# A change to a kernel

A Trainium2 kernel in raw Bass. Each change is traced through the code before it is run; then its result is given, and at the end why.

## The inputs

From the reference program:

~~~python
D_MODEL = 1024
BATCH = 1
SEQ = 256
DEPTH = 2
GRID_W = 64
NA_HEADS = 8
NA_HEAD_DIM = 64
NA_WIDTH = NA_HEADS * NA_HEAD_DIM
NA_WIN_R = 8
NA_WIN_C = 16
DA_HEADS = 4
DA_HEAD_DIM = 64
DA_V_DIM = 2 * DA_HEAD_DIM
DA_WIDTH = DA_HEADS * DA_V_DIM
MIX_WIDTH = NA_WIDTH + DA_WIDTH
IN_COLS = 4 * NA_WIDTH + 4 * DA_WIDTH
Q_BLOCK = 128
T5_BUCKETS = 32
T5_MAX_EXACT = 8
T5_MAX_DIST = 128
NORM_EPS = 1e-6
SUBLN_EPS = 1e-5
N_A_LAYERS = DEPTH // 2
N_B_LAYERS = DEPTH - N_A_LAYERS
POOL_WINDOWS = (2, 4, 8, 16)
N_POOL_GROUPS = len(POOL_WINDOWS)
POOL_GROUP = D_MODEL // N_POOL_GROUPS
HEAD_DIM = 128
N_HEADS = D_MODEL // HEAD_DIM
MOBA_BLOCK = 256
MOBA_TOPK = 3
Q_CHUNK = 64
D_FF = ((8 * D_MODEL // 3 + 255) // 256) * 256
ROPE_THETA = 10000.0
EPS = 1e-6
N_SUBLAYERS = 3
N_MOD = 3 * N_SUBLAYERS
MACARON_WEIGHT = 0.5
_drawn_inputs = setup_inputs
def setup_inputs(seed=0):
    out = dict(first_inputs(seed))
    for name, value in second_inputs(seed + 1).items():
        if name != "x":
            out[name + "_2"] = value
    return out
def setup_inputs(seed=0):
    import zlib
    import numpy as np
    out = dict(_drawn_inputs(seed))
    spreads = {}
    factors = {'norm_g': 5.13,
     'na_rpb': 4.675,
     'subln_g': 8.0,
     'final_g': 4.998,
     'kv_norm_2': 5.571,
     'k_norm_2': 8.0,
     'q_norm_2': 8.0}
    for name, (base, spread) in spreads.items():
        noise = np.random.default_rng([zlib.crc32(name.encode()), seed]).standard_normal(out[name].shape)
        drawn = base * np.exp(spread * noise) if base else spread * noise
        out[name] = __import__('jax').numpy.asarray(drawn.astype(out[name].dtype))
    for name, factor in factors.items():
        out[name] = (out[name] * factor).astype(out[name].dtype)
    return out
~~~

## The kernel

This version passes the check below. Parts that the changes do not touch are left out, as marked.

~~~python
import math
from contextlib import ExitStack
import numpy as np
import concourse.bass as bass
from concourse import mybir
ALU = mybir.AluOpType
ACT = mybir.ActivationFunctionType
AX = mybir.AxisListType
F32 = mybir.dt.float32
F32R = mybir.dt.float32r
P = 128
D = 1024
T = 256
NT = T // P
KC = D // P
DEPTH = 2
# ... lines 17 to 28 stand in the diff
NEG = -1e30
N_VEC = 20
FOLDS = ((0, 1), (2, 3, 4, 5), (6, 7), (8, 9, 10), (11, 12, 13), (14, 15, 16), (17, 18), (19,))
QUAD = 32
QUIET = (("pool", ("up", 0, 1)), ("kv", ("up", 1, 0)))
ADA_RING = 4
# ... lines 35 to 52 left out
IN_GROUPS = (("q", "b"), ("k", "b"), ("v", "b"), ("q", "a"), ("k", "a"), ("v", "a"), ("g", "b"), ("g", "a"))
class Signals:
    def __init__(self, ctx, nc, known):
        self.ctx, self.nc, self.known = ctx, nc, known
        self.sems, self.count, self.seen = {}, {}, {}
    def sem(self, kind):
        if kind not in self.sems:
            self.sems[kind] = self.ctx.enter_context(self.nc.semaphore(kind))
        return self.sems[kind]
    def inc(self, kind, *key):
        self.count[kind] = self.count.get(kind, 0) + 1
        assert (kind, key) not in self.seen, (kind, key)
        self.seen[kind, key] = self.count[kind]
        return self.sem(kind), 1
    def same(self, kind, key, other, other_key):
        self.seen[kind, key] = (other, self.seen[other, other_key])
    def at(self, kind, *key):
        assert not self.known or (kind, key) in self.known, (kind, key)
        value = self.known.get((kind, key), 1)
        if isinstance(value, tuple):
            kind, value = value
        return self.sem(kind), value
# ... lines 75 to 95 left out
        column_groups(("up", layer, i), ffn_in[layer, i],
                      [((g * GC, (g + 1) * GC), (DFF + g * GC, DFF + (g + 1) * GC)) for g in range(NG)])
        row_pairs(("down", layer, i), ffn_out[layer, i])
    for layer in range(DEPTH):
# ... lines 100 to 127 left out
def program(nc, known, x_in, w_in, w_out, ffn_in, ffn_out, pool_w, w_kv, w_q, w_o, ada_w, kv_ada_w,
# ... lines 129 to 134 left out
    HALF_SLOTS = KC // 2
# ... lines 136 to 138 left out
    for layer in range(DEPTH):
# ... lines 140 to 167 left out
        for layer in range(DEPTH):
# ... lines 169 to 174 left out
    with ExitStack() as ctx:
        S = Signals(ctx, nc, known.get("signals", {}))
        job_bank, acc_bank = Banks(known.get("jobs", {})), Banks(known.get("accs", {}))
        def sb(name, shape, dt=F32, where=None):
# ... lines 179 to 192 left out
        ident = sb("ident", [P, P])
# ... lines 194 to 200 left out
        stat = sb("stat", [P, 64])
# ... lines 202 to 209 left out
        ffn_act = hn[:, 1, :].rearrange("p (r t c) -> p r t c", r=2, t=NT)
        with ExitStack() as one:
            qT = {b: sb(f"q{b}T", [P, 4, T], where=one) for b in "ab"}
            kT = {b: sb(f"k{b}T", [P, 4, T], where=one) for b in "ab"}
            vv = {b: sb(f"v{b}", [P, NT, 512], where=one) for b in "ab"}
            gg = {b: sb(f"g{b}", [P, NT, 512], where=one) for b in "ab"}
            lg1 = sb("lg1", [P, 2, NT, T], where=one)
            pr1 = sb("pr1", [P, 4, NT, T], where=one)
            pT1 = sb("pT1", [P, 2, NT, T], where=one)
            bias1 = sb("bias1", [P, BIASES, NT, T], where=one)
# ... lines 220 to 243 left out
        raw_in = [ctx.enter_context(nc.semaphore(f"raw_in{i}")) for i in range(RAW)]
        ada_in = [ctx.enter_context(nc.semaphore(f"ada_in{i}")) for i in range(ADA_RING)]
        bias_in = [ctx.enter_context(nc.semaphore(f"bias_in{i}")) for i in range(BIASES)]
        x_in_sem = [ctx.enter_context(nc.semaphore(f"x_loaded{t}")) for t in range(NT)]
# ... lines 248 to 251 left out
        row_out = {name: ctx.enter_context(nc.semaphore(f"row_out{i}")) for i, name in enumerate(ROWS)}
        row_in = {name: ctx.enter_context(nc.semaphore(f"row_in{i}")) for i, name in enumerate((*ROWS, "final"))}
        stores = [name for steps in ROW_STORES.values() for name in steps.values()]
        half_in = ctx.enter_context(nc.semaphore("first_half_loaded"))
        first_in = ctx.enter_context(nc.semaphore("first_constants_loaded"))
        const_in = ctx.enter_context(nc.semaphore("constants_loaded"))
        late_in = ctx.enter_context(nc.semaphore("late_constants_loaded"))
        mask_in = ctx.enter_context(nc.semaphore("mask_loaded"))
        out_sem = ctx.enter_context(nc.semaphore("out_stored"))
        first_consts = [(ident[:], identity), (gcols[:], norm_cols)]
        consts = [(bcols[:], ada_b_cols),
# ... lines 263 to 268 stand in the diff
            return stat[:, i:i + n]
        NORMS = {"a0": (0, None), "a1": (1, None), "f00": (3, (0, 1)), "pool": (4, (3, 4)),
# ... lines 271 to 273 left out
        for layer in range(DEPTH):
# ... lines 275 to 306 left out
        def na_stat(h):
            return 4 + 4 * (h % 4)
# ... lines 309 to 315 left out
        def da_stat(h, m):
            return 20 + 4 * (2 * (h % 2) + m)
# ... lines 318 to 325 left out
            return mods[:, vecs[1], :], mods[:, vecs[0], :]
        PAIRS = ((0, 0), (1, 0), (1, 1))
# ... lines 328 to 334 stand in the diff
                parts = units[u]
                into = raw[:, u % RAW, :].rearrange("p (k n) -> p k n", k=parts[0].shape[1])
                at = 0
                if u == 0:
                    for k in range(0, 4, 2):
                        sp.dma_start(into[:, k:k + 2, :], parts[0][:, k:k + 2, :]).then_inc(
                            raw_in[0] if k else half_in, 16)
                for part in parts if u else ():
                    n = part.shape[2]
# ... lines 344 to 350 stand in the diff
                for j in ada_at(u - 1):
                    if j >= ADA_RING:
                        sp.wait_ge(*S.at("ada_used", j - ADA_RING))
                    part, pair = divmod(j, HALF_SLOTS)
                    w, col = vec_src[part // 2]
                    col += 512 * (part % 2)
                    rows = w[2 * pair * P:(2 * pair + 2) * P, col:col + 512].rearrange("(k p) n -> p k n", p=P)
                    sp.dma_start(ada_raw[:, j % ADA_RING], rows).then_inc(ada_in[j % ADA_RING], 16)
            assert ada_after[-1] <= NU - 3
            sp.wait_ge(*S.at("x_ready", "end", 0))
            sp.dma_start(out[0:P, :], x[:, 0, :]).then_inc(out_sem, 16)
            for c in range(2):
                cols = slice(c * 512, (c + 1) * 512)
                sp.wait_ge(*S.at("end_half_ready", c))
                sp.dma_start(out[P:2 * P, cols], x[:, 1, cols]).then_inc(out_sem, 16)
            sp.wait_ge(out_sem, 16 * 3)
# ... lines 367 to 371 left out
        def _(pool):
# ... lines 373 to 400 left out
            def rope_keys(g):
                pool.wait_ge(*S.at("kv_copied", g))
                pool.wait_ge(*S.at("trig_ready"))
                for t in range(NT):
                    src = qk[:, t, g * 512:(g + 1) * 512].rearrange("p (h d) -> p h d", d=DH)
# ... lines 406 to 492 left out
        def _(act):
# ... lines 494 to 518 left out
            def stage_second(name, t, scale, shift, part, kind="xT_done"):
# ... lines 520 to 522 left out
                for k in (2 * part, 2 * part + 1):
                    kk = 4 + k
                    block_ = bank(b)[:, k * P:(k + 1) * P]
                    ins = act.activation(block_, block_, ACT.Identity, scale=scale[:, kk:kk + 1],
                                         bias=shift[:, kk:kk + 1] if shift is not None else 0.0)
# ... lines 528 to 539 left out
            def norm(name, last, front=norm_front):
# ... lines 541 to 552 left out
                stat, scaled = front(name, 1)
# ... lines 554 to 557 left out
            def copy_pT(into, b, width, *key):
                act.wait_ge(*S.at("pT_done", *key))
                act.activation(into, bank(b)[:, 0:width], ACT.Copy).then_inc(*S.inc("pT_ready", *key))
            def row_store(name):
# ... lines 562 to 565 left out
                act.activation(mod_lines[:, i % 2, :], bank(job_bank["row", name])[0:KC, 0:P], ACT.Copy).then_inc(
                    *S.inc("row_copied", name))
                act.wait_ge(*S.at("row_copied", name))
                act.dma_start(row_of[name].rearrange("o (k p) -> (o k) p", p=P), mod_lines[:, i % 2, :]).then_inc(
                    row_out[name], 16)
# ... lines 571 to 587 stand in the diff
            act.activation(ccol[:, 1, 0:1], minus_half[:, 0:1], ACT.Exp).then_inc(*S.inc("tables_loaded"))
            def encoder_work(layer, s):
                for what, i in short_work(layer, s):
                    if what == "da_pT":
# ... lines 592 to 600 stand in the diff
                        if i:
                            act.wait_ge(*S.at("sub_squares", layer, i - 1))
                        act.activation(hn[:, :, 512 + i * P:512 + (i + 1) * P],
                                       bank(b)[:, 0:NT * P].rearrange("p (t c) -> p t c", t=NT), ACT.Copy)
# ... lines 605 to 608 left out
                    elif what == "yT":
                        for part in range(2):
                            stage_second(("y", layer), i, subc[:, layer, :], None, part, "yT_done")
                        high_part(("y", layer), i, 1, "yT_done")
                    elif what == "na_scores":
# ... lines 614 to 626 stand in the diff
                act.activation(w_hi[:, 0, 0:UNIT // 2], raw[:, 0, 0:UNIT // 2], ACT.Copy).then_inc(
                    *S.inc("first_hi_ready"))
                act.wait_ge(raw_in[0], 16)
                act.activation(w_hi[:, 0, UNIT // 2:UNIT], raw[:, 0, UNIT // 2:UNIT], ACT.Copy).then_inc(
# ... lines 631 to 642 left out
                for t in range(NT):
                    act.wait_ge(x_in_sem[t], 16)
                    act.activation(hn[:, t, :], x[:, t, :], ACT.Square, accum_out=st(t)).then_inc(
# ... lines 646 to 648 left out
            for layer in range(DEPTH):
# ... lines 650 to 654 left out
                if layer == 0:
# ... lines 656 to 658 left out
                    act.activation(lamt[:, :, 2:4], lamt[:, :, 0:2], ACT.Exp).then_inc(*S.inc("lambda_exp"))
                    load_bias(0)
                    load_bias(1)
                for s in range(32):
                    for g in range(8):
                        if s == group_end(g):
                            what, kind = IN_GROUPS[g]
# ... lines 666 to 669 left out
                            def evacuate(into, fn=ACT.Copy, at=0, scale=1.0):
                                if layer:
                                    return act.activation(into, ps[:, b:b + 2, :], fn, scale=scale)
                                for t in range(NT):
                                    ins = act.activation(into[:, t, :], bank(b + t), fn, scale=st(at + t))
                                return ins
                            if what in "qk":
                                if g:
# ... lines 678 to 684 stand in the diff
                    if column_fill(s):
                        fill(u0 + column_fill(s))
                if layer == DEPTH - 1:
                    act.dma_start(row[:], final_row.broadcast_to([P, D])).then_inc(row_in["final"], 16)
# ... lines 689 to 695 left out
            def final_front(name, t):
                def stat():
                    final_stat(name, t)
                def scaled():
                    act.wait_ge(*S.at("x_ready", "f00", t))
                    act.wait_ge(*S.at("rsqrt_ready", "f00", t))
                    act.activation(hn[:, t, :], hn[:, t, :], ACT.Copy, scale=st(2 + t)).then_inc(
# ... lines 703 to 715 left out
            def copy_kT(s):
                if s in K_T:
                    g = K_T[s]
                    for pair in range(2):
                        act.wait_ge(*S.at("kT_done", g, pair))
                        b = job_bank["kT", g, pair]
                        h0 = 4 * g + 2 * pair
                        act.activation(kvT[:, h0:h0 + 2, :].rearrange("p h c -> p (h c)"), bank(b), ACT.Copy).then_inc(
                            *S.inc("kT_ready", g, pair))
            def ffn(layer, i):
                name = ("up", layer, i)
                u0 = first[name]
                def high_act(g):
                    act.wait_ge(*S.at("actT_done", name, g))
                    b = job_bank["actT", name, g]
                    act.activation(a_hi[:, 2 * g:2 * g + 2, :].rearrange("p k c -> p (k c)"), bank(b),
                                   ACT.Copy).then_inc(*S.inc("a_hi_ready", name, g))
                for s in range(4 * NG):
                    for g in range(NG):
                        if s == group_end(g):
                            act.wait_ge(*S.at("acc_done", name, g, 1))
                            if g:
                                act.wait_ge(*S.at("act_ready", name, g - 1))
                            b = acc_bank[(*name, g)]
                            act.activation(ffn_tanh, ps[:, b:b + 2, 0:GC], ACT.Tanh, scale=0.5).then_inc(
# ... lines 741 to 746 stand in the diff
                        row_store(ROW_STORES[name][s])
                    if name == ("up", 0, 0) and s in (38, 42):
# ... lines 749 to 763 left out
            def pooled_high_half(t, half):
                b = job_bank["mix", t, half]
                act.wait_ge(*S.at("mix_done", t, half))
                act.activation(h_hi[:, 4 * half:4 * half + 4, t * P:(t + 1) * P],
                               bank(b).rearrange("p (k c) -> p k c", k=4), ACT.Copy).then_inc(
# ... lines 769 to 791 left out
            for s in range(16):
# ... lines 793 to 798 left out
                for g in [g for g in range(4) if group_end(g) == s]:
                    act.wait_ge(*S.at("acc_done", "kv", g, 1))
                    b = acc_bank["kv", g]
                    into = (qk if g < 2 else kvv)[:, :, (g % 2) * 512:(g % 2) * 512 + 512]
# ... lines 803 to 829 left out
            def mb_exps(t, c, heads=range(4)):
                rs = mb_stat(t, c)
# ... lines 832 to 885 left out
        def _(dve):
# ... lines 887 to 935 left out
            def ada(j):
# ... lines 937 to 939 left out
                for i in range(2):
# ... lines 941 to 945 left out
                    into = ada_acc[:] if k == KC - 1 else acc
# ... lines 947 to 991 left out
            def stage_first(name, t, scale, shift, kind="xT_done"):
                b = job_bank[kind, name, t, 0]
                dve.wait_ge(*S.at(kind, name, t, 0))
                both = bank(b).rearrange("p (k c) -> p k c", k=4)
# ... lines 996 to 1045 left out
            def first_norm():
# ... lines 1047 to 1070 left out
                dve.tensor_scalar(st(0, NT), st(0, NT), 1.0 / D, EPS, ALU.mult, ALU.add).then_inc(
                    *S.inc("mean_ready", "a0"))
                lows(4)
                dve.wait_ge(*S.at("rsqrt_ready", "a0"))
                dve.tensor_scalar(st(2, NT), st(0, NT), 0.5, None, ALU.mult).then_inc(*S.inc("half_root_ready"))
# ... lines 1076 to 1088 stand in the diff
                for layer in range(DEPTH):
                    link(dve.tensor_tensor(lamr[:, layer, 0:4:2, :], lamr[:, layer, 0:4:2, :],
                                           lamr[:, layer, 1:4:2, :], ALU.mult))
                for layer in range(DEPTH):
                    ins = dve.tensor_reduce(lamt[:, layer, 0:2], lamr[:, layer, 0:4:2, :], AX.X, ALU.add)
# ... lines 1094 to 1144 left out
            def encoder_work(layer, s):
                for what, h in short_work(layer, s):
                    if what == "ada_reduce":
                        reduce_vectors(h)
                    elif what == "qkT":
                        q_or_k, kind = IN_GROUPS[h]
                        into = (qT if q_or_k == "q" else kT)[kind]
# ... lines 1152 to 1160 stand in the diff
                            bias_wait(n)
                            if h:
# ... lines 1163 to 1169 stand in the diff
                        for m in range(2):
                            if h:
# ... lines 1172 to 1178 stand in the diff
                        dve.wait_ge(*S.at("exp_ready", "da", layer, h, 0))
                        dve.wait_ge(*S.at("exp_ready", "da", layer, h, 1))
                        link(dve.reciprocal(st(r1, 2), st(r1, 2)))
                        link(dve.scalar_tensor_tensor(out=st(r1, 2), in0=st(r1, 2), scalar=lamt[:, layer, 4:5],
                                                      in1=st(r0, 2), op0=ALU.mult, op1=ALU.mult))
# ... lines 1184 to 1187 left out
                        dve.reciprocal(st(52 + NT * h, NT), st(r0, NT)).then_inc(*S.inc("diff_ready", layer, h))
                    elif what == "na_out":
                        r = stat[:, na_stat(2 * h):na_stat(2 * h) + 8].rearrange("p (j c) -> p c j", c=4)[:, 0:NT, :]
                        dve.wait_ge(*S.at("exp_ready", "na", layer, 2 * h + 1))
                        link(dve.reciprocal(r, r))
                        dve.wait_ge(*S.at("out_done", "na", layer, h))
                        b = job_bank["out", "na", layer, h]
                        pair = hn[:, :, h * 2 * DH_NA:(h + 1) * 2 * DH_NA].rearrange("p t (j d) -> p t j d", j=2)
                        dve.tensor_tensor(pair, bank(b)[:, 0:NT * P].rearrange("p (t j d) -> p t j d", t=NT, j=2),
                                          r.unsqueeze(3).broadcast_to([P, NT, 2, DH_NA]), ALU.mult).then_inc(
# ... lines 1198 to 1257 left out
                dve.tensor_scalar(x[:, t, :], hn[:, t, :], st(t), None, ALU.mult).then_inc(*S.inc("x_ready", "f00", t))
            def ffn(layer, i):
# ... lines 1260 to 1297 left out
                fill(d + 2)
                low_act(NG - 1)
# ... lines 1300 to 1305 stand in the diff
            def gate01(t):
                dve.wait_ge(*S.at("acc_done", ("pool",), t))
                both = bank(acc_bank[("pool",), t], 2)
                dve.wait_ge(row_in["pool"], 16)
                dve.tensor_tensor(both, both, pool_gate, ALU.mult).then_inc(*S.inc("gated01", t))
            def add01(t):
                dve.wait_ge(*S.at("gated01", t))
                dve.tensor_tensor(x[:, t, :], bank(acc_bank[("pool",), t], 2), x[:, t, :], ALU.add).then_inc(
                    *S.inc("x_ready", "f01", t))
            def modulate_half(t, half):
# ... lines 1316 to 1322 left out
                dve.tensor_tensor(hn[:, t, c], hn[:, t, c], pool_rows[:, 1, c], ALU.add).then_inc(
# ... lines 1324 to 1361 left out
            def rope_views(t, c):
                src = bank(acc_bank["q", c] + t).rearrange("p (h d) -> p h d", d=DH)
# ... lines 1364 to 1422 left out
            def mb_logits(t, c, heads=range(4)):
                rs = mb_stat(t, c)
# ... lines 1425 to 1503 left out
        def _(pe):
            uses, last_job = [], {b: None for b in JOB_BANKS}
            def job(kind, key, freed):
                b = next(iter(last_job))
                before = last_job.pop(b)
                if before:
                    pe.wait_ge(*S.at(*before))
                last_job[b] = freed
                job_bank[(kind, *key)] = b
                return b
# ... lines 1514 to 1619 left out
            def transpose_half(name, t, half, event, waits=()):
                lhs_wait(waits)
                b = job(event, (name, t, half), ("h_lo_ready", name, t, half))
                src = {"f01": x_hat01, "a0": x}.get(name, hn)
# ... lines 1624 to 1653 left out
            def encoder_work(layer, s):
                for what, h in short_work(layer, s):
                    if what == "ada":
                        fold_sums(h)
                    elif what == "qkT":
                        pe.wait_ge(*S.at("qk_staged", layer, h))
                        for pair in range(2):
                            b = job("qkT", (layer, h, pair), ("qkT_half" if pair == 0 else "qkT_ready", layer, h))
                            for c in range(2):
                                for t in range(NT):
                                    col = (2 * pair + c) * P
# ... lines 1665 to 1710 stand in the diff
                        pe.wait_ge(*S.at("v_ready", layer, "b"))
                        pe.wait_ge(*S.at("pT_ready", *key))
                        b = job("out", key, ("sub_squares", layer, h))
                        for t in range(NT):
                            for c in range(NT):
                                ins = pe.matmul(bank(b)[:, t * P:(t + 1) * P], pT1[:, h % 2, c, t * P:(t + 1) * P],
# ... lines 1717 to 1727 left out
            for layer in range(DEPTH):
# ... lines 1729 to 1739 left out
                def freed(g):
                    what, kind = IN_GROUPS[g]
# ... lines 1742 to 1759 left out
            def keys_T(s):
                if s in K_T:
# ... lines 1762 to 1764 left out
                    for pair in range(2):
                        b = job("kT", (g, pair), ("kT_ready", g, pair))
                        for c in range(2):
                            for t in range(NT):
                                col = g * 512 + (2 * pair + c) * P
                                ins = pe.transpose(bank(b)[:, c * T + t * P:c * T + (t + 1) * P],
                                                   rot[:, t, col:col + P], ident[:])
                        ins.then_inc(*S.inc("kT_done", g, pair))
            def ffn(layer, i, norm_name, gate_vec, after_name):
                name, down = ("up", layer, i), ("down", layer, i)
                def actT(g):
                    pe.wait_ge(*S.at("act_ready", name, g))
# ... lines 1777 to 1784 stand in the diff
                    b = job("row", (row_name,), ("row_copied", row_name))
                    pe.transpose(bank(b)[0:KC, 0:P], mods[:, ROWS[row_name], :], ident[:]).then_inc(
# ... lines 1787 to 1915 left out
            del last_job[ADA_BANK]
            norm_T("f11", 0)
# ... lines 1918 to 1923 stand in the diff
    start = np.clip(c - WIN_C // 2, 0, GRID_W - WIN_C)
    dr = r[None, :] - r[:, None] + WIN_R - 1
    dc = c[None, :] - c[:, None] + WIN_C - 1
    inside = (c[None, :] >= start[:, None]) & (c[None, :] < start[:, None] + WIN_C)
    assert rows <= WIN_R
    return dr, np.clip(dc, 0, 2 * WIN_C - 2), inside
def t5_index():
    rel = np.arange(T)[None, :] - np.arange(T)[:, None]
    a = np.abs(rel)
    af = np.maximum(a, 1).astype(np.float32)
    large = 8 + (np.log(af / np.float32(8)) / np.float32(math.log(128 / 8)) * np.float32(8)).astype(np.int32)
    return np.where(rel > 0, 16, 0) + np.where(a < 8, a, np.minimum(large, 15))
# ... lines 1936 to 1944 left out
def kernel(**inputs):
    import concourse.bacc as bacc
    from concourse.bass_utils import run_bass_kernel_spmd
    def get(name):
        return np.ascontiguousarray(np.asarray(inputs[name]))
    def cols(a):
        return np.moveaxis(a.reshape(*a.shape[:-1], KC, P), -1, 0)
    def tiles(a):
# ... lines 1953 to 1958 stand in the diff
    lam = np.stack([get(f"lambda_{n}") for n in ("q1", "k1", "q2", "k2")], axis=1)
    arrays = {
        "x_in": get("x").reshape(T, D),
        "w_in": get("w_in"), "w_out": get("w_out"), "ffn_in": get("ffn_w_in_2"), "ffn_out": get("ffn_w_out_2"),
        "pool_w": get("pool_w_2"), "w_kv": get("w_kv_2"), "w_q": get("w_q_2"), "w_o": get("w_o_2"),
        "ada_w": get("ada_w_2"), "kv_ada_w": get("kv_ada_w_2"),
        "norm_cols": cols(np.concatenate([get("norm_g"), get("final_g")[None], get("norm_g_2").reshape(6, D),
# ... lines 1966 to 1973 stand in the diff
        "qk_rows": np.broadcast_to(np.stack([get("q_norm_2")[0], get("k_norm_2")]), (P, 2, DH)),
        "pool_cols": cols(get("pool_scale_2")[0]),
        "rope": tiles(np.stack([np.cos(angle), np.sin(angle)]).astype(f32).transpose(1, 0, 2).reshape(T, DH))
        .reshape(P, NT, 2, DH // 2),
        "causal": np.concatenate([np.where(np.arange(n)[None, :] <= np.arange(P)[:, None] + n - P, f32(0), f32(NEG))
# ... lines 1979 to 1993 left out
~~~

## The check

Each version is built for the chip and then run in the instruction-level simulator with its race detector on. The run must end, and the outputs must be finite and agree with the reference within bounds. A version can fail by a data race, a semaphore race, a deadlock, NaN or inf, wrong values, a read of memory that it has not written, or a refusal by the build. The simulator fills memory that was never written with NaN and refuses most reads of bytes that still belong to an earlier tile. The race detector takes semaphore waits and drains, with what follows from them, as order. Queue order serves between TensorE's matmuls and transposes, except in the row-tile case below; on another engine it does not order a compute instruction's write after an earlier compute instruction's read, whatever the distance. It also counts as data races, when nothing orders them, two engines on one PSUM bank and 32-partition quadrant, reads included; two matmuls from different row tiles of one tiling mode into one bank and quadrant; and two Pool instructions in which different Q7 cores both read or both write the same 16 partitions, the cores being counted from each operand's start partition. A wait on an engine's compute instruction covers its earlier compute instructions. Most reads of SBUF or PSUM bytes last written under another tensor's name are refused, padding included.

## Change 1, to the kernel above

~~~diff
--- before.py
+++ after.py
@@ -17,12 +17,15 @@
 HEADS_NA, DH_NA = 8, 64
 HEADS_DA, DV_DA = 4, 128
 GRID_W, WIN_R, WIN_C = 64, 8, 16
+GRID_R = T // GRID_W
+QB = 64
 DFF = 2816
 GC = 256
 NG = DFF // GC
 NH, DH = 8, 128
 UNIT = 2048
 LOW_PIECE = 512
+X_AWAY, X_BACK = 13, 25
 RAW, RING = 6, 4
 BIASES = 2
 EPS, SUB_EPS = 1e-6, 1e-5
@@ -263,6 +266,20 @@
                   (ccol[:, 0, :], c_cols), (subc[:], sub_cols), (poolc[:], pool_cols),
                   (lamr[:], lam_rows), (qk_norm[:], qk_rows), (trig[:], rope)]
         N_FIRST, N_CONST = 16 * len(first_consts), 16 * len(consts)
+        x_rows = nc.dram_tensor("x_rows", (T, D), F32, kind="Internal").ap()
+        x_away = ctx.enter_context(nc.semaphore("x_away"))
+        x_back = ctx.enter_context(nc.semaphore("x_back"))
+        def grid_rows(dram, t):
+            n = P // GRID_R
+            return dram.rearrange("(r c) d -> c r d", r=GRID_R)[t * n:(t + 1) * n]
+        def column_rows(to, t):
+            return to[:, t, :].rearrange("(c r) d -> c r d", r=GRID_R)
+        k_mix = kT["b"]
+        v_mix = qT["b"].rearrange("p k c -> p (k c)").rearrange("p (m c) -> p m c", m=2)
+        K_NEAR = [(kT["a"], 0), (k_mix, 0), (k_mix, P), (kT["a"], P)]
+        V_NEAR = [vv["a"][:, 0, :], v_mix[:, 0, :], v_mix[:, 1, :], vv["a"][:, 1, :]]
+        def near_bias(i):
+            return bias1[:, i % BIASES].rearrange("p t k -> p (t k)")[:, 0:NT * P].rearrange("p (t k) -> p t k", t=NT)
         def bank(b, n=1):
             return ps[:, b:b + n, :].rearrange("p b c -> p (b c)")
         def st(i, n=1):
@@ -328,7 +345,7 @@
         block = ctx.enter_context(nc.Block())
         @block.sync
         def _(sp):
-            sp.dma_start(x[:, 0, :], x_in[0:P, :]).then_inc(x_in_sem[0], 16)
+            sp.dma_start(column_rows(x, 0), grid_rows(x_in, 0)).then_inc(x_in_sem[0], 16)
             for u in range(NU):
                 if u >= RAW:
                     sp.wait_ge(*S.at("unit_used", u - RAW))
@@ -344,7 +361,7 @@
                     sp.dma_start(into[:, :, at:at + n], part).then_inc(raw_in[u % RAW], 16)
                     at += n
                 if u == 0:
-                    sp.dma_start(x[:, 1, :], x_in[P:2 * P, :]).then_inc(x_in_sem[1], 16)
+                    sp.dma_start(column_rows(x, 1), grid_rows(x_in, 1)).then_inc(x_in_sem[1], 16)
                 if u == 3:
                     for to, src in consts:
                         sp.dma_start(to, src).then_inc(const_in, 16)
@@ -571,17 +588,17 @@
             def row_load(name, into=row):
                 act.wait_ge(row_out[name], 16)
                 act.dma_start(into[:], row_of[name].broadcast_to([P, D])).then_inc(row_in[name], 16)
-            def exps(s, w, rs, *key):
+            def exps(s, w, rs, n, *key):
                 for t in range(NT):
-                    ins = act.activation(pr1[:, w, t, :], lg1[:, s, t, :], ACT.Exp, bias=st(rs + 2 + t), scale=-1.0,
+                    ins = act.activation(pr1[:, w, t, 0:n], lg1[:, s, t, 0:n], ACT.Exp, bias=st(rs + 2 + t), scale=-1.0,
                                          accum_out=st(rs + t))
                 ins.then_inc(*S.inc("exp_ready", *key))
             def load_bias(i):
                 if i >= len(heads_one):
                     return
                 layer, kind, h = heads_one[i]
-                act.dma_start(bias1[:, i % BIASES], na_bias[layer, h] if kind == "na" else t5_bias[h]).then_inc(
-                    bias_in[i % BIASES], 16)
+                into, src = (near_bias(i), na_bias[layer, h]) if kind == "na" else (bias1[:, i % BIASES], t5_bias[h])
+                act.dma_start(into, src).then_inc(bias_in[i % BIASES], 16)
             for into, src in first_consts:
                 act.dma_start(into, src).then_inc(first_in, 16)
             act.wait_ge(*S.at("minus_half_ready"))
@@ -592,9 +609,8 @@
                         key = ("da", layer, i)
                         copy_pT(pT1[:, i % 2].rearrange("p k q -> p (k q)"), job_bank[("pT", *key)], 512, *key)
                     elif what == "na_pT":
-                        for h in (2 * i, 2 * i + 1):
-                            key = ("na", layer, h)
-                            copy_pT(pT1[:, h % 2].rearrange("p k q -> p (k q)"), job_bank[("pT", *key)], 512, *key)
+                        key = ("na", layer, i)
+                        copy_pT(pT1[:, i % 2].rearrange("p k q -> p (k q)"), job_bank[("pT", *key)], 512, *key)
                     elif what == "da_out":
                         act.wait_ge(*S.at("out_done", "da", layer, i))
                         b = job_bank["out", "da", layer, i]
@@ -614,13 +630,13 @@
                         for h in (2 * i, 2 * i + 1):
                             act.wait_ge(*S.at("row_max_ready", "na", layer, h))
                             load_bias(heads_one.index((layer, "na", h)) + BIASES)
-                            exps(h % 2, h % 4, na_stat(h), "na", layer, h)
+                            exps(h % 2, h % 4, na_stat(h), P, "na", layer, h)
                     elif what == "da_scores":
                         for m in range(2):
                             act.wait_ge(*S.at("row_max_ready", "da", layer, i, m))
                             if m:
                                 load_bias(heads_one.index((layer, "da", i)) + BIASES)
-                            exps(m, 2 * (i % 2) + m, da_stat(i, m), "da", layer, i, m)
+                            exps(m, 2 * (i % 2) + m, da_stat(i, m), T, "da", layer, i, m)
             def first_norm():
                 scale, _ = norm_cols_of("a0")
                 act.wait_ge(half_in, 16)
@@ -678,7 +694,13 @@
                                     act.wait_ge(*S.at("qkT_done", layer, {1: 0, 3: 1, 4: 3}[g], 1))
                                 evacuate(qk_stage).then_inc(*S.inc("qk_staged", layer, g))
                             elif what == "v":
-                                evacuate(vv[kind][:]).then_inc(*S.inc("v_ready", layer, kind))
+                                ins = evacuate(vv[kind][:])
+                                if kind == "a":
+                                    for m, t, rows in ((0, 0, slice(0, P)), (1, 1, slice(0, P)), (0, 1, slice(0, 32)),
+                                                       (1, 0, slice(96, P))):
+                                        ins = act.activation(v_mix[rows, m, :], bank(b + t)[rows], ACT.Copy,
+                                                             scale=1.0 if layer else stat[rows, t:t + 1])
+                                ins.then_inc(*S.inc("v_ready", layer, kind))
                             else:
                                 evacuate(gg[kind][:], ACT.Tanh, 2, 0.5).then_inc(*S.inc("gate_tanh", layer, kind))
                     encoder_work(layer, s)
@@ -741,6 +763,14 @@
                                 *S.inc("tanh_ready", name, g))
                     if s in ACT_T:
                         high_act(ACT_T[s])
+                    if name == ("up", 0, 0) and s == X_AWAY:
+                        for t in range(NT):
+                            act.wait_ge(*S.at("x_ready", "f00", t))
+                            act.dma_start(grid_rows(x_rows, t), column_rows(x, t)).then_inc(x_away, 16)
+                    if name == ("up", 0, 0) and s == X_BACK:
+                        act.wait_ge(x_away, 16 * NT)
+                        for t in range(NT):
+                            act.dma_start(x[:, t, :], x_rows[t * P:(t + 1) * P, :]).then_inc(x_back, 16)
                     if name == ("up", 1, 0):
                         copy_kT(s + 16)
                     if s in ROW_STORES[name]:
@@ -1076,13 +1106,12 @@
                 fill(3)
             def bias_wait(i):
                 dve.wait_ge(bias_in[i % BIASES], 16 * (i // BIASES + 1))
-            def logits(s, rs, i, *key):
-                b = job_bank[("scores", *key)]
+            def logits(s, rs, bias, *key):
+                b, n = job_bank[("scores", *key)], bias.shape[-1]
                 dve.wait_ge(*S.at("scores_done", *key))
                 for t in range(NT):
-                    ins = dve.tensor_tensor_reduce(lg1[:, s, t, :], bank(b)[:, t * T:(t + 1) * T],
-                                                   bias1[:, i % BIASES, t, :], -1.0, 3.0e38, ALU.add, ALU.min,
-                                                   st(rs + 2 + t))
+                    ins = dve.tensor_tensor_reduce(lg1[:, s, t, 0:n], bank(b)[:, t * n:(t + 1) * n], bias[:, t, :], -1.0,
+                                                   3.0e38, ALU.add, ALU.min, st(rs + 2 + t))
                 ins.then_inc(*S.inc("row_max_ready", *key))
             def constants():
                 dve.wait_ge(const_in, N_CONST)
@@ -1152,9 +1181,14 @@
                         for pair in range(2):
                             dve.wait_ge(*S.at("qkT_done", layer, h, pair))
                             b = job_bank["qkT", layer, h, pair]
-                            dve.tensor_scalar(into[:, 2 * pair:2 * pair + 2, :].rearrange("p k c -> p (k c)"), bank(b),
-                                              DH_NA ** -0.5 if q_or_k == "q" else 1.0, None, ALU.mult).then_inc(
-                                *S.inc("qkT_half" if pair == 0 else "qkT_ready", layer, h))
+                            ins = dve.tensor_scalar(into[:, 2 * pair:2 * pair + 2, :].rearrange("p k c -> p (k c)"),
+                                                    bank(b), DH_NA ** -0.5 if q_or_k == "q" else 1.0, None, ALU.mult)
+                            if (q_or_k, kind) == ("k", "a"):
+                                mixed, both = k_mix[:, 2 * pair:2 * pair + 2, :], bank(b).rearrange("p (k c) -> p k c", k=2)
+                                for to, n, at in ((32, 192, 32), (0, 32, P), (P + 96, 32, 96)):
+                                    ins = dve.tensor_scalar(mixed[:, :, to:to + n], both[:, :, at:at + n], 1.0, None,
+                                                            ALU.mult)
+                            ins.then_inc(*S.inc("qkT_half" if pair == 0 else "qkT_ready", layer, h))
                     elif what == "na_scores":
                         for head in (2 * h, 2 * h + 1):
                             n = heads_one.index((layer, "na", head))
@@ -1163,7 +1197,7 @@
                                 dve.wait_ge(*S.at("exp_ready", "na", layer, head - 2))
                             else:
                                 dve.wait_ge(*S.at("exp_ready", "da", layer, HEADS_DA - 1, head))
-                            logits(head % 2, na_stat(head), n, "na", layer, head)
+                            logits(head % 2, na_stat(head), near_bias(n), "na", layer, head)
                     elif what == "da_scores":
                         n = heads_one.index((layer, "da", h))
                         bias_wait(n)
@@ -1172,7 +1206,7 @@
                                 dve.wait_ge(*S.at("exp_ready", "da", layer, h - 1, m))
                             elif layer:
                                 dve.wait_ge(*S.at("exp_ready", "na", layer - 1, HEADS_NA - 2 + m))
-                            logits(m, da_stat(h, m), n, "da", layer, h, m)
+                            logits(m, da_stat(h, m), bias1[:, n % BIASES], "da", layer, h, m)
                     elif what == "diff":
                         w = 2 * (h % 2)
                         r0, r1 = da_stat(h, 0), da_stat(h, 1)
@@ -1300,6 +1334,7 @@
                 fill(d + NG - 1)
             norm("f00", first["up", 0, 0] - 1, final_update)
             ffn(0, 0)
+            dve.wait_ge(x_back, 16 * NT)
             update = add_update(("down", 0, 0), "pool", ("down", 0, 0))
             assert vec_end[4] <= first["down", 0, 0] + 6 and vec_end[7] <= first["pool"] - 1
             u = first["pool"]
@@ -1665,46 +1700,65 @@
                                     ins = pe.transpose(bank(b)[:, c * T + t * P:c * T + (t + 1) * P],
                                                        qk_stage[:, t, col:col + P], ident[:])
                             ins.then_inc(*S.inc("qkT_done", layer, h, pair))
-                    elif what in ("na_scores", "da_scores"):
-                        kind = "a" if what == "na_scores" else "b"
+                    elif what == "da_scores":
                         if h == 0:
-                            pe.wait_ge(*S.at("qkT_ready", layer, 4 if kind == "a" else 1))
-                        keys = [("na", layer, 2 * h + j) if kind == "a" else ("da", layer, h, j) for j in range(2)]
+                            pe.wait_ge(*S.at("qkT_ready", layer, 1))
+                        keys = [("da", layer, h, j) for j in range(2)]
                         b = [job("scores", key, ("row_max_ready", *key)) for key in keys]
                         for t in range(NT):
                             for j in range(2):
                                 rows = slice(j * DH_NA, (j + 1) * DH_NA)
                                 ins = pe.matmul(bank(b[j])[:, t * T:(t + 1) * T],
-                                                qT[kind][rows, h, t * P:(t + 1) * P], kT[kind][rows, h, :],
+                                                qT["b"][rows, h, t * P:(t + 1) * P], kT["b"][rows, h, :],
                                                 start=True, stop=True)
                                 if t == NT - 1:
                                     ins.then_inc(*S.inc("scores_done", *keys[j]))
-                    elif what in ("na_pT", "da_pT"):
-                        for i in range(2 if what == "na_pT" else 1):
-                            if what == "na_pT":
-                                key, w = ("na", layer, 2 * h + i), (2 * h + i) % 4
-                                pe.wait_ge(*S.at("exp_ready", *key))
-                            else:
-                                key, w = ("da", layer, h), 2 * (h % 2)
-                                pe.wait_ge(*S.at("diff_ready", layer, h))
-                            b = job("pT", key, ("pT_ready", *key))
+                    elif what == "na_scores":
+                        if h % 2 == 0:
+                            pe.wait_ge(*S.at("qkT_ready" if h else "qkT_half", layer, 4))
+                        keys = [("na", layer, 2 * h + j) for j in range(2)]
+                        b = [job("scores", key, ("row_max_ready", *key)) for key in keys]
+                        for t in range(NT):
+                            for e in range(2):
+                                keys_of, at = K_NEAR[2 * t + e]
+                                for j in range(2):
+                                    rows = slice(j * DH_NA, (j + 1) * DH_NA)
+                                    ins = pe.matmul(bank(b[j])[e * QB:(e + 1) * QB, t * P:(t + 1) * P],
+                                                    qT["a"][rows, h, t * P + e * QB:t * P + (e + 1) * QB],
+                                                    keys_of[rows, h, at:at + P], start=True, stop=True)
+                                    if t == NT - 1 and e:
+                                        ins.then_inc(*S.inc("scores_done", *keys[j]))
+                    elif what == "da_pT":
+                        key, w = ("da", layer, h), 2 * (h % 2)
+                        pe.wait_ge(*S.at("diff_ready", layer, h))
+                        b = job("pT", key, ("pT_ready", *key))
+                        for t in range(NT):
+                            for c in range(NT):
+                                ins = pe.transpose(bank(b)[:, c * T + t * P:c * T + (t + 1) * P],
+                                                   pr1[:, w, t, c * P:(c + 1) * P], ident[:])
+                        ins.then_inc(*S.inc("pT_done", *key))
+                    elif what == "na_pT":
+                        key = ("na", layer, h)
+                        b = job("pT", key, ("pT_ready", *key))
+                        for j in range(2):
+                            pe.wait_ge(*S.at("exp_ready", "na", layer, 2 * h + j))
                             for t in range(NT):
-                                for c in range(NT):
-                                    ins = pe.transpose(bank(b)[:, c * T + t * P:c * T + (t + 1) * P],
-                                                       pr1[:, w, t, c * P:(c + 1) * P], ident[:])
-                            ins.then_inc(*S.inc("pT_done", *key))
+                                ins = pe.transpose(bank(b)[:, j * T + t * P:j * T + (t + 1) * P],
+                                                   pr1[:, (2 * h + j) % 4, t, 0:P], ident[:])
+                        ins.then_inc(*S.inc("pT_done", *key))
                     elif what == "na_out":
                         pe.wait_ge(*S.at("v_ready", layer, "a"))
                         b = job("out", ("na", layer, h), ("y_ready", "na", layer, h))
+                        pe.wait_ge(*S.at("pT_ready", "na", layer, h))
                         for j in range(2):
                             head = 2 * h + j
-                            pe.wait_ge(*S.at("pT_ready", "na", layer, head))
                             for t in range(NT):
                                 at = t * P + j * DH_NA
-                                for c in range(NT):
-                                    ins = pe.matmul(bank(b)[:, at:at + DH_NA], pT1[:, j, c, t * P:(t + 1) * P],
-                                                    vv["a"][:, c, head * DH_NA:(head + 1) * DH_NA], start=(c == 0),
-                                                    stop=(c == NT - 1))
+                                for e in range(2):
+                                    ins = pe.matmul(bank(b)[e * QB:(e + 1) * QB, at:at + DH_NA],
+                                                    pT1[:, h % 2, j, t * P + e * QB:t * P + (e + 1) * QB],
+                                                    V_NEAR[2 * t + e][:, head * DH_NA:(head + 1) * DH_NA], start=True,
+                                                    stop=True)
                         ins.then_inc(*S.inc("out_done", "na", layer, h))
                     elif what == "da_out":
                         key = ("da", layer, h)
@@ -1777,8 +1831,13 @@
                     b = job("actT", (name, g), ("a_lo_ready", name, g))
                     for t in range(NT):
                         for c in range(2):
-                            ins = pe.transpose(bank(b)[:, c * T + t * P:c * T + (t + 1) * P],
-                                               ffn_act[:, g % 2, t, c * P:(c + 1) * P], ident[:])
+                            into, turn = bank(b)[:, c * T + t * P:c * T + (t + 1) * P], ident[:]
+                            if name == ("up", 0, 0):
+                                n = P // GRID_R
+                                by_row = bank(b)[:, c * T:(c + 1) * T].rearrange("p (r q) -> p r q", r=GRID_R)
+                                into = by_row[:, :, t * n:(t + 1) * n]
+                                turn = ident.rearrange("p (c r) -> p r c", r=GRID_R)
+                            ins = pe.transpose(into, ffn_act[:, g % 2, t, c * P:(c + 1) * P], turn)
                     ins.then_inc(*S.inc("actT_done", name, g))
                 def turn_row(row_name):
                     pe.wait_ge(*S.at("mod_ready", ROWS[row_name]))
@@ -1918,6 +1977,12 @@
             o_half(3, 1)
             ffn(1, 1, "f11", 19, "end")
         return {"signals": S.seen, "jobs": job_bank.given, "accs": acc_bank.given}
+def by_columns():
+    c, r = np.divmod(np.arange(T), GRID_R)
+    return r * GRID_W + c
+def slot_keys():
+    s = np.arange(P)
+    return np.stack([s, s + P * (s < 32), s + P * (s < 96), s + P])
 def dense_bias_index():
     rows = T // GRID_W
     r, c = np.divmod(np.arange(T), GRID_W)
@@ -1953,6 +2018,9 @@
         return np.moveaxis(a.reshape(*a.shape[:-2], NT, P, a.shape[-1]), -3, -2)
     dr, dc, inside = dense_bias_index()
     f32 = np.float32
+    order, slots = by_columns(), slot_keys()
+    near = (order[:, None], order[slots[np.arange(T) // QB]])
+    assert inside[near].sum() == inside.sum()
     ada_b = get("ada_b_2").reshape(DEPTH, 9, D)
     inv = (10000.0 ** (-np.arange(0, DH, 2, dtype=np.float64) / DH)).astype(f32)
     angle = (np.arange(T, dtype=f32)[:, None] * inv[None, :]).astype(np.float64)
@@ -1966,8 +2034,8 @@
                                           get("kv_norm_2")[None]])),
         "ada_b_cols": cols(np.concatenate([ada_b[0], get("kv_ada_b_2").reshape(2, D), ada_b[1]])),
         "c_cols": cols(get("c_2")[0]),
-        "na_bias": tiles(np.where(inside, get("na_rpb")[:, :, dr, dc], f32(NEG)).astype(f32)),
-        "t5_bias": tiles(np.moveaxis(get("t5_table")[t5_index()], -1, 0)),
+        "na_bias": tiles(np.where(inside[near], get("na_rpb")[:, :, dr[near], dc[near]], f32(NEG)).astype(f32)),
+        "t5_bias": tiles(np.moveaxis(get("t5_table")[t5_index()[order[:, None], order[None, :]]], -1, 0)),
         "lam_rows": np.broadcast_to(lam, (P, *lam.shape)),
         "sub_cols": np.concatenate([np.ones((P, DEPTH, 4), f32),
                                     np.broadcast_to(get("subln_g").T[:, :, None], (P, DEPTH, 4))], axis=2),
~~~

### Trace

1. Hunks in order.
- Constants: `GRID_R` = 4, `QB` = 64, `X_AWAY, X_BACK = 13, 25`.
- Setup: DRAM `x_rows`, semaphores `x_away` and `x_back`, views `grid_rows`/`column_rows`, `k_mix` over `kT["b"]`, `v_mix` over `qT["b"]`, tables `K_NEAR`/`V_NEAR`, `near_bias` over `bias1`.
- SP: both `x` loads permute tokens to column order.
- ACT: `exps` width n, `load_bias` target, one `copy_pT` per head pair, four extra writes to `v_mix`, DMAs `x`→`x_rows`→`x`.
- DVE: `logits` width, three extra writes to `k_mix`, a wait on `x_back`.
- PE: near scores in 64-row blocks, one pT bank per pair, near `na_out`, permuted `actT` transposes.
- Host: `by_columns`, `slot_keys`, both biases reindexed.

2. Token order. `by_columns` gives position s → row s%4, column s//4. `grid_rows(x_in, 0)` is `(r c) d -> c r d` with c in 0..31, so partition 4c+r receives row 64r+c. For t=1, c is 32..63. Position 128+4·0+1 gets token 64+32 = 96, and `by_columns` at 129 gives c=32, r=1, also 96. The loaded order equals the host's order.

3. The DMA's SBUF view: does `to[:, t, :].rearrange("(c r) d -> c r d", r=GRID_R)` address the right partitions? It is [4 rows, 32], [1 row, 4], [1, 1024]; dim 1 steps whole partitions. The Trainium skill's DMA page warns that such a non-leading dim builds and runs but mis-addresses on chip, since the partition comes from dim 0 only. These two dims are uniform and fold to [row, 128], [1, 1024], unlike the page's `(k p) f -> p k f`. Whether the builder folds them is not printed, nor whether the simulator takes the flat reading. This stays the largest open risk: unfolded and read by dim 0 only, it would leave three partitions in four of `x` unwritten.

4. Slot coverage. Column starts are clip(c-8, 0, 48). Block 0 (columns 0..15) needs 0..22 and holds keys 0..127, columns 0..31. Block 1 (16..31) needs 8..38 and holds keys 32..159, columns 8..39. Block 2 (32..47) needs 24..54 and holds 96..223, columns 24..55. Block 3 needs 40..63 and holds 32..63. The host assertion on `inside[near].sum()` therefore holds, and softmax loses nothing.

5. `k_mix` against the slots. The triples `(32,192,32), (0,32,P), (P+96,32,96)` write columns 32..223, 0..31 from keys 128..159, and 224..255 from keys 96..127. Row 1 of `slot_keys` is 128..159 then 32..127; row 2 is 128..223 then 96..127. Both match `(k_mix, 0)` and `(k_mix, P)`. The three ranges are disjoint, so no DVE write meets another. The final `ins` carries the increment, covering all four instructions.

6. `v_mix`. [P, 4, 256] flattens to 1024, then [P, 2, 512]. m=0 copies tile 0, then partitions 0..31 from tile 1; m=1 copies tile 1, then 96..127 from tile 0. This matches rows 1 and 2. Layer 0's scale `stat[rows, t:t+1]` equals `st(at + t)` with at=0. Partition starts 0 and 96 with 32 rows are quadrant-aligned. Does the narrow write overlap the earlier full one on ACT? Yes: a write after a write, with the other half's write between. The check denies queue order to a write after an earlier read; this is not one, and ACT is a strict FIFO. A small doubt remains.

7. Reuse of `qT["b"]` and `kT["b"]`. Readers are PE's da scores; new writers are DVE at `qkT` group 4 and ACT at the v "a" evacuation, group 5. DVE waits `qkT_done` layer 4 and ACT waits on group 5's accumulation, both PE events. They cover da score 3 if PE issues it earlier; `short_work`'s lines are left out. da scores need only group 1, while na head 0 already waits `exp_ready` of da head 3, so the queue visibly runs da before na. In layer 1, `qkT` group 0 rewrites `qT["b"]` after PE transposes that follow layer 0's `na_out`, and PE order covers those reads. Both views keep the original tensor names.

8. na scores. For h=0 the wait is `qkT_half` group 4, which covers chunks 0 and 1; h=2 waits `qkT_ready`, covering 2 and 3. Earlier DVE work includes `qT["a"]`. Matmul: K=64 on rows 64j, M=64, output partitions 64e. Bank b[j] receives row tile j only, so the two row tiles never share a bank. Column tiles differ by e. With t=1, e=1: `qT["a"][.., 192:256]` against `kT["a"][.., 128:256]` into columns 128..255. `logits` with n=128 reads `t*n`, the same columns. The last matmul of each j increments.

9. Bias. `near_bias` is the first 256 elements of the slot as [P,2,128]; the host array is [.., P, 2, 128]. Slot reuse still waits `row_max_ready`. `t5_bias` is reindexed by `order` on both axes.

10. pT and output. One bank holds 2·256 columns for the pair; exp waits precede each head's transposes, and `pr1` is read only in 0:P, which `exps` wrote. ACT's `copy_pT(pT1[:, i % 2])` makes k=j and q=query. `na_out` for t=1, e=0, j=1 reads queries 128..191 of head 2h+1 and `V_NEAR[2]`, slot row 2. K=128, M=64, `start=True` and `stop=True`, so no accumulation crosses a cleared zero region. Writing pT1 slot i%2 follows `pT_done` i, after `na_out` i-2 on PE. The visible producer and consumers of the new pair keys agree.

11. `actT`. `out = in.T @ identity`, per the Trainium skill's TensorE page. `turn` column (r,c) is identity column 4c+r, and `into` is [P,4,32] at r·64 + 32t + c. Output column 64r+32t+c takes input row 4c+r: natural order. t=0 and t=1 fill disjoint columns of all 256. fp32 output at a stride is legal. Whether the transpose builder insists on a two-dimensional identity is not printed.

12. Residual. At s=13 ACT waits `x_ready f00`, then stores x in natural rows; at s=25 it waits 32 on `x_away`, the full count of both DMAs, and loads rows back. DVE waits 32 on `x_back` before `add_update(("down", 0, 0), ...)`. Full counts make the shared semaphores safe. Earlier readers of `x` for f00's statistics lie behind `rsqrt_ready` and the up matmuls, which ACT's earlier `acc_done` waits cover. f00 transposes take `hn`, not `x`. Down products and x are both in natural order from then on, which the pool windows, rope and causal mask need.

13. Weighing. Arithmetic, slots, PSUM tiles and counts all close. The riskiest new access is the partition-split SBUF view of the `x` DMAs; its uniform `(c r)` split names exactly the 128 rows, though lowering is unseen. Next come the ACT overlap in `v_mix` and the unseen schedule of da scores. No certain fault was found; the forecast is a pass, with moderate doubt.

Verdict before the run: it passes the check (chance of passing: 66 in 100).

### Result

The version was refused by the build.

~~~text
AssertionError: Cannot rearrange SBTensorHandle or PSumTensorHandle across different partitions
  line 2057, in build: return nc, program(nc, known, **args, out=out)
  line 346, in program: @block.sync
  line 348, in _: sp.dma_start(column_rows(x, 0), grid_rows(x_in, 0)).then_inc(x_in_sem[0], 16)
  line 276, in column_rows: return to[:, t, :].rearrange("(c r) d -> c r d", r=GRID_R)
~~~

## Trying a fix

Step 3 found this place and left it open: the call `column_rows(x, 0)` fails at `to[:, t, :].rearrange("(c r) d -> c r d", r=GRID_R)`, because the builder refuses a `rearrange` that splits the partition dimension of an SBTensorHandle. The store and reload views share it, so every permutation must move off SBUF.

~~~diff
--- before.py
+++ after.py
@@ -270,9 +270,6 @@
         x_away = ctx.enter_context(nc.semaphore("x_away"))
         x_back = ctx.enter_context(nc.semaphore("x_back"))
-        def grid_rows(dram, t):
-            n = P // GRID_R
-            return dram.rearrange("(r c) d -> c r d", r=GRID_R)[t * n:(t + 1) * n]
-        def column_rows(to, t):
-            return to[:, t, :].rearrange("(c r) d -> c r d", r=GRID_R)
+        def grid_row(dram, r):
+            return dram.rearrange("(c r) d -> r c d", r=GRID_R)[r]
         k_mix = kT["b"]
         v_mix = qT["b"].rearrange("p k c -> p (k c)").rearrange("p (m c) -> p m c", m=2)
@@ -346,5 +343,5 @@
         @block.sync
         def _(sp):
-            sp.dma_start(column_rows(x, 0), grid_rows(x_in, 0)).then_inc(x_in_sem[0], 16)
+            sp.dma_start(x[:, 0, :], x_in[0:P, :]).then_inc(x_in_sem[0], 16)
             for u in range(NU):
                 if u >= RAW:
@@ -362,5 +359,5 @@
                     at += n
                 if u == 0:
-                    sp.dma_start(column_rows(x, 1), grid_rows(x_in, 1)).then_inc(x_in_sem[1], 16)
+                    sp.dma_start(x[:, 1, :], x_in[P:2 * P, :]).then_inc(x_in_sem[1], 16)
                 if u == 3:
                     for to, src in consts:
@@ -767,9 +764,10 @@
                         for t in range(NT):
                             act.wait_ge(*S.at("x_ready", "f00", t))
-                            act.dma_start(grid_rows(x_rows, t), column_rows(x, t)).then_inc(x_away, 16)
+                            act.dma_start(x_rows[t * P:(t + 1) * P, :], x[:, t, :]).then_inc(x_away, 16)
                     if name == ("up", 0, 0) and s == X_BACK:
                         act.wait_ge(x_away, 16 * NT)
-                        for t in range(NT):
-                            act.dma_start(x[:, t, :], x_rows[t * P:(t + 1) * P, :]).then_inc(x_back, 16)
+                        for r in range(GRID_R):
+                            t, p0 = divmod(r * GRID_W, P)
+                            act.dma_start(x[p0:p0 + GRID_W, t, :], grid_row(x_rows, r)).then_inc(x_back, 16)
                     if name == ("up", 1, 0):
                         copy_kT(s + 16)
@@ -1335,5 +1333,5 @@
             norm("f00", first["up", 0, 0] - 1, final_update)
             ffn(0, 0)
-            dve.wait_ge(x_back, 16 * NT)
+            dve.wait_ge(x_back, 16 * GRID_R)
             update = add_update(("down", 0, 0), "pool", ("down", 0, 0))
             assert vec_end[4] <= first["down", 0, 0] + 6 and vec_end[7] <= first["pool"] - 1
@@ -2027,5 +2025,5 @@
     lam = np.stack([get(f"lambda_{n}") for n in ("q1", "k1", "q2", "k2")], axis=1)
     arrays = {
-        "x_in": get("x").reshape(T, D),
+        "x_in": get("x").reshape(T, D)[order],
         "w_in": get("w_in"), "w_out": get("w_out"), "ffn_in": get("ffn_w_in_2"), "ffn_out": get("ffn_w_out_2"),
         "pool_w": get("pool_w_2"), "w_kv": get("w_kv_2"), "w_q": get("w_q_2"), "w_o": get("w_o_2"),
~~~

The host lays `x_in` out by `order`, as it already does the biases, so both loads are plain and keep their counts of 16. The store is plain too; each of four reloads gathers DRAM rows 4c+r into 64 adjacent partitions, and DVE waits for 64. No partition dimension is split. Open risks are the permuted identity in the `actT` transposes, the overlapping `v_mix` writes and unprinted uses of `x_in`. A pass is somewhat likelier than not. Chance of passing: 66 in 100.

The patched version failed with a data race.

~~~text
RaceCondition: Single-core race (core 0)
WRITE(qbT) without proper synchronization with prior op WRITE(qbT) which is Activation instruction #83, but this WRITE is only synchronized with Activation instructions through #69.
Prior Instruction I-1548 : ACT Activation out=[dt.float32@qbT_set:[[1024, 128], [1, 512]]] in=[dt.float32@ps_set+1024:[[4096, 128], [1, 512]], 0, dt.float32@stat_set:[[64, 128], [1, 1]], 0] func=ActivationFunctionType.Copy 
Current Instruction I-1550 : ACT Activation out=[dt.float32@qbT_set:[[1024, 32], [1, 512]]] in=[dt.float32@ps_set+1536:[[4096, 32], [1, 512]], 0, dt.float32@stat_set+1:[[64, 32], [1, 1]], 0] func=ActivationFunctionType.Copy 
~~~

### A second try, on top of the first

The first fault is gone: the build went through, and a race that it hid now shows, the doubt left in step 6. In `v_mix`, instruction I-1548 writes all 128 partitions of slot row 0 from tile 0, and I-1550 writes partitions 0..31 of the same 512 columns from tile 1. Both are ACT instructions, and the message says that I-1550 is ordered after ACT only through #69, while the earlier write is #83. Being queued second does not order the overlapping write. Slot row 1 has the same overlap at partitions 96..127. The repair has to supply either a wait, an explicit drain or disjoint writes; cutting the full copies so that each partition is written once needs no new semaphore. The three `k_mix` ranges are already disjoint.

~~~diff
--- before.py
+++ after.py
@@ -694,5 +694,6 @@
                                 ins = evacuate(vv[kind][:])
                                 if kind == "a":
-                                    for m, t, rows in ((0, 0, slice(0, P)), (1, 1, slice(0, P)), (0, 1, slice(0, 32)),
+                                    for m, t, rows in ((0, 1, slice(0, 32)), (0, 0, slice(32, 64)), (0, 0, slice(64, P)),
+                                                       (1, 1, slice(0, 64)), (1, 1, slice(64, 96)),
                                                        (1, 0, slice(96, P))):
                                         ins = act.activation(v_mix[rows, m, :], bank(b + t)[rows], ACT.Copy,
~~~

Six pieces now write the two slot rows: 0..31, 32..63 and 64..127 for row 0, then 0..63, 64..95 and 96..127 for row 1. They are disjoint, cover every partition, and keep input and output on the same partitions. The last still raises `v_ready` for all. Starts at 32 and 64 are quadrant-aligned. The remaining risk lies in later parts the run had not reached, such as the residual reload and the permuted identity. Chance of passing: 70 in 100.

The patched version passed the check.

The check's pass confirms the repair as a whole; no run tested the store, the reloads or the `actT` hunk alone, and the patched version was not run on a chip. The patch cures both faults. It gives up the permuting SP loads and needs six `v_mix` copies for four. "The store and reload views share it" is false: the reload was `x[:, t, :]`. So is "every permutation": `ident.rearrange("p (c r) -> p r c", ...)` stays.

## Why change 1 failed

The first rule comes from the message: a view of an SBTensorHandle or PSumTensorHandle may not be rearranged across partitions, and the `rearrange` is refused as soon as it is called. The Trainium skill's DMA page warns of SBUF views whose non-leading dim steps whole partitions, but says they build; the two differ on that point. Before the change, both loads used plain slices of `x`.

The second rule is the check's: outside TensorE, a write over an earlier write of the same bytes needs a wait or a drain, also on one engine. Before the change, the "v" branch held only the evacuation into `vv`, which wrote each tile once, so no overlap could arise.

On a chip. The build refuses this version, so no program exists and nothing reaches a chip.

The trace in hindsight. Step 3 stopped at the right expression and then let it go: "These two dims are uniform and fold to [row, 128]". It asked how the pattern would be lowered and never whether `rearrange` accepts a split partition axis on an SBUF tensor. Step 13 repeated this by counting that the split "names exactly the 128 rows", which the builder does not weigh. The printed code gave a hint: the other SBUF and PSUM views that are rearranged keep `p` whole, as in `rearrange("p (r t c) -> p r t c", ...)`, while splits of the leading axis stand on DRAM tensors, such as the `"(k p) n -> p k n"` view of the weights.

Step 6 found the overlap in `v_mix` and closed it with "ACT is a strict FIFO". It read the check's clause on a write after an earlier read as if a write after a write were exempt, though the check takes waits and drains as order and lets queue order serve between TensorE's matmuls and transposes, except in the row-tile case. The run after the first try reported that race. In the patched version the six pieces are disjoint, so no order between them is needed.

To carry over. When a change permutes tokens held on partitions, check that no `rearrange` on an SBUF or PSUM tensor splits the leading axis, even where the pieces would fold back into consecutive rows. Put the permutation on the DRAM side or the host, and reach partitions by slices. When a buffer is patched together from several copies, write each byte once or, outside TensorE, put a wait or a drain between the overlapping writes, on one engine too.
